# A change to a kernel

A Trainium2 kernel in raw Bass. Each change is traced through the code before it is run; then its result is given, and at the end why.

## The inputs

From the reference program:

~~~python
D_MODEL = 1024
BATCH = 1
SEQ = 512
DEPTH = 1
DEC_BATCH = 8
DEC_SEQ = 4
PAST_LEN = 4096
PAGE_SIZE = 128
MLSTM_WIDTH = D_MODEL // 2
MLSTM_HEADS = 4
MLSTM_DK = MLSTM_WIDTH // MLSTM_HEADS
MLSTM_DV = MLSTM_WIDTH // MLSTM_HEADS
CONV_WIDTH = D_MODEL - MLSTM_WIDTH
CONV_KERNEL = 31
CONV_GROUPS = 8
MIX_WIDTH = MLSTM_WIDTH + CONV_WIDTH
CHUNK = 64
IN_COLS = 4 * MLSTM_WIDTH + 2 * MLSTM_HEADS + 2 * CONV_WIDTH
PEER_HEADS = 8
N_KEYS = 128
N_EXPERTS = N_KEYS * N_KEYS
PEER_TOPK = 16
PEER_KEY_DIM = 256
PEER_HALF = PEER_KEY_DIM // 2
PEER_BLOCK = 256
EPS = 1e-6
kernel_name = 'hymba_mlstm_conformer_peer_step'
_drawn_inputs = setup_inputs
def setup_inputs(seed: int = 0) -> dict:
    key = jax.random.key(seed)
    ks = jax.random.split(key, 24)
    f32 = jnp.float32
    nrm = lambda k, s: jax.random.normal(k, s, dtype=f32)
    x_prompt = nrm(ks[0], (BATCH, SEQ, D_MODEL))
    x_sample = nrm(ks[1], (DEC_BATCH, DEC_SEQ, D_MODEL))
    state_C = 0.1 * nrm(ks[2], (DEPTH, DEC_BATCH, MLSTM_HEADS, MLSTM_DK, MLSTM_DV))
    state_n = 0.5 * nrm(ks[3], (DEPTH, DEC_BATCH, MLSTM_HEADS, MLSTM_DK))
    state_m = nrm(ks[4], (DEPTH, DEC_BATCH, MLSTM_HEADS))
    state_conv = 0.5 * nrm(ks[5], (DEPTH, DEC_BATCH, CONV_KERNEL - 1, CONV_WIDTH))
    norm_mix = 1.0 + 0.02 * nrm(ks[6], (DEPTH, D_MODEL))
    w_in = nrm(ks[7], (DEPTH, D_MODEL, IN_COLS)) * D_MODEL ** -0.5
    b_i = 0.1 * nrm(ks[8], (DEPTH, MLSTM_HEADS))
    b_f = 3.0 + 0.5 * nrm(ks[9], (DEPTH, MLSTM_HEADS))
    b_gates = jnp.concatenate([b_i, b_f], axis=-1)
    w_dw = nrm(ks[10], (DEPTH, CONV_KERNEL, CONV_WIDTH)) * CONV_KERNEL ** -0.5
    b_dw = 0.02 * nrm(ks[11], (DEPTH, CONV_WIDTH))
    gn_gain = 1.0 + 0.02 * nrm(ks[12], (DEPTH, CONV_WIDTH))
    gn_bias = 0.02 * nrm(ks[13], (DEPTH, CONV_WIDTH))
    w_out = nrm(ks[14], (DEPTH, MIX_WIDTH, D_MODEL)) * MIX_WIDTH ** -0.5
    norm_ffn = 1.0 + 0.02 * nrm(ks[15], (DEPTH, D_MODEL))
    w_query = nrm(ks[16], (DEPTH, D_MODEL, PEER_HEADS * PEER_KEY_DIM)) * D_MODEL ** -0.5
    keys1 = nrm(ks[17], (DEPTH, PEER_HEADS, N_KEYS, PEER_HALF)) * PEER_HALF ** -0.5
    keys2 = nrm(ks[18], (DEPTH, PEER_HEADS, N_KEYS, PEER_HALF)) * PEER_HALF ** -0.5
    u_experts = nrm(ks[19], (DEPTH, N_EXPERTS, D_MODEL)) * D_MODEL ** -0.5
    v_experts = 0.1 * nrm(ks[20], (DEPTH, N_EXPERTS, D_MODEL))
    norm_final = 1.0 + 0.02 * nrm(ks[21], (D_MODEL,))
    return {'x_prompt': x_prompt, 'x_sample': x_sample,
            'state_C': state_C, 'state_n': state_n, 'state_m': state_m, 'state_conv': state_conv,
            'norm_mix': norm_mix, 'w_in': w_in, 'b_gates': b_gates, 'w_dw': w_dw, 'b_dw': b_dw,
            'gn_gain': gn_gain, 'gn_bias': gn_bias, 'w_out': w_out, 'norm_ffn': norm_ffn,
            'w_query': w_query, 'keys1': keys1, 'keys2': keys2, 'u_experts': u_experts,
            'v_experts': v_experts, 'norm_final': norm_final}
def setup_inputs(seed=0):
    import zlib
    import numpy as np
    out = dict(_drawn_inputs(seed))
    spreads = {}
    factors = {'b_dw': 3.539, 'gn_gain': 5.921, 'gn_bias': 7.27, 'norm_ffn': 8.0, 'norm_final': 2.741}
    for name, (base, spread) in spreads.items():
        noise = np.random.default_rng([zlib.crc32(name.encode()), seed]).standard_normal(out[name].shape)
        drawn = base * np.exp(spread * noise) if base else spread * noise
        out[name] = __import__('jax').numpy.asarray(drawn.astype(out[name].dtype))
    for name, factor in factors.items():
        out[name] = (out[name] * factor).astype(out[name].dtype)
    return out
~~~

## The kernel

This version passes the check below. Parts that the changes do not touch are left out, as marked.

~~~python
import concourse.bass as bass
from concourse import mybir
from contextlib import ExitStack
D = 1024
KC = D // 128
SEQ, NB, NT = 512, 8, 4
NS = NB * NT
H = 4
CC = 4
TAPS = 31
HIST = TAPS - 1
QC = 16
PH = 8
TOPK = 16
PICKS = PH * TOPK
EPS = 1e-6
NEG = -1e30
LOW = -3e38
PAIRS = [(0, 1, 16, 0), (1, 1, 8, 16), (2, 1, 5, 24), (3, 1, 4, 29), (4, 1, 3, 33), (5, 3, 2, 36), (8, 8, 1, 42)]
CAND = 50
HITS = 8
TILES = [(NS, 0, 0), (128, NS, 0), (128, 0, 1), (128, 128, 1), (128, 256, 1)]
GROUPS = [(0, 1), (2, 3, 4)]
WIDTH = [NS + 128, 384]
GMAX = 384
XN_SLOT = [0, 1, 2, 3, 0]
N_IN, N_OUT = 24, 8
N_W = N_IN + N_OUT + QC
W_SLOTS = 4
KINDS_IN = [("g", c) if h == 0 else ("a", c) for c in range(CC) for h in range(2)] + \
           [(kind, c) for kind in "kqvo" for c in range(H)]
PAUSE = 18
U_SLOTS, V_SLOTS = 8, 4
N_PICK = [PICKS * NS // 128] + [PICKS] * 4
FIRST_PICK = [sum(N_PICK[:t]) for t in range(5)]
BLOCK = 8
LEAD = 4
def pp_jobs():
    jobs = []
    for g, tiles in enumerate(GROUPS):
        jobs += [("xT", t, half) for t in tiles for half in range(2)]
        jobs += [("gate_i", g), ("gate_f", g)]
        jobs += [("in", g, i) for i in range(N_IN)]
        jobs += [("mean", g, c) for c in range(CC)] + [("var", g, c) for c in range(CC)]
        for t in tiles:
            jobs += [("kTr", t), ("hT", t)]
        jobs += [("out", g, j) for j in range(N_OUT)]
        jobs += [("x2T", t, half) for t in tiles for half in range(2)]
        for c in range(QC):
            jobs += [("query", g, c), ("score", g, c)]
    return {name: n for n, name in enumerate(jobs)}
class Steps:
    def __init__(self, engine, sem):
        self.engine, self.sem, self.n = engine, sem, 0
    def __call__(self, ins):
        self.n += 1
        ins.then_inc(self.sem, 1)
    def done(self, but=0):
        if self.n - but > 0:
            self.engine.wait_ge(self.sem, self.n - but)
def build(nc, a, o):
    f32, u32 = mybir.dt.float32, mybir.dt.uint32
    ALU, ACT, AX = mybir.AluOpType, mybir.ActivationFunctionType, mybir.AxisListType
    ds = bass.ds
    J = pp_jobs()
    with ExitStack() as ctx:
        def sb(name, shape, dt=f32):
            return ctx.enter_context(nc.sbuf_tensor(name, shape, dt))
        def sem(name):
            return ctx.enter_context(nc.semaphore(name))
        def view(region_, at, **dims):
            n = 1
            for d in dims.values():
                n *= d
            flat = region_[:, at:at + n]
            if len(dims) == 1:
                return flat
            names = " ".join(dims)
            return flat.rearrange(f"p ({names}) -> p {names}", **dims)
        W = sb("w_ring", [128, W_SLOTS, KC, 128])
        x = sb("x_res", [128, 5, D])
        xn = sb("x_normed", [128, 4, D])
# ... lines 83 to 94 left out
        qry = mixT[:, 0:2, :]
        u_ring = sb("u_ring", [128, U_SLOTS * D])
        v_ring = sb("v_ring", [128, V_SLOTS * D])
        U = [u_ring[:, s * D:(s + 1) * D] for s in range(U_SLOTS)]
        V = [v_ring[:, s * D:(s + 1) * D] for s in range(V_SLOTS)]
# ... lines 100 to 102 left out
        BT = view(v_ring, 3136, h=H, n=NS)
# ... lines 104 to 110 left out
        kw = view(scratch, 1024, h=H, e=128)
        kwS = sigo[0:NS, 2, :, :]
        R = view(scratch, 1536, k=7, n=128)[0:4]
        lf = scratch[0:4, 1536:1536 + GMAX]
        topv = view(scratch, 0, c=QC, k=TOPK)
        topi = view(scratch, 256, c=QC, k=TOPK)
        topf = view(scratch, 512, c=QC, k=TOPK)
        cand = view(scratch, 768, h=PH, c=CAND)
        ceid = view(scratch, 1168, h=PH, c=CAND)
        best = view(scratch, 1568, h=PH, k=TOPK)
        pos = view(scratch, 1696, h=PH, k=TOPK)
        posf = view(scratch, 1824, h=PH, k=TOPK)
        hit = view(scratch, 1952, k=HITS, c=CAND)
        eid = scratch[:, 2352:2480]
        idx = sb("expert_idx", [128, 3, PICKS], u32)
        sub = sb("score_minus_max", [128, 2, PICKS])
        dots = sb("dots", [128, 2, PICKS])
        z = sb("z", [128, 2, PICKS])
        u_idx = sb("u_idx_now", [128, 2, BLOCK], u32)
        v_idx = sb("v_idx_now", [128, 2, BLOCK], u32)
        diag = sb("diag", [128, V_SLOTS, 128])
        ident = sb("ident", [128, 128])
        fold = sb("fold", [128, NS])
        halves = sb("halves", [128, 128])
        negP = sb("neg_prompt", [128, 128])
        negS = sb("neg_sample", [NS, NS])
        sel = sb("sel", [4, H, 128])
        bmask = sb("batch_mask", [NS, NB])
        ones = sb("ones", [128, 1])
        iota_i = sb("iota_i", [128, CAND], mybir.dt.int32)
        iota = sb("iota", [128, CAND])
        zero = sb("zero", [4, 1])
        keepS = sb("keep_sample", [4, NS])
        dropS = sb("drop_sample", [4, NS])
        eps = sb("eps", [128, 1])
        gmix = sb("gain_mix", [128, KC])
        wg = sb("w_gates", [128, KC, 2 * H])
        bi = sb("b_i", [4, 1])
        bf = sb("b_f", [4, 1])
# ... lines 150 to 163 left out
        den = sb("den", [128, H])
        ss = sb("sum_squares", [128, 3, 5])
        rstd = sb("rstd", [128, 3, 5])
        zsum = sb("z_sum", [128, PH])
        credit = sb("credit", [128, 2])
        pp = [ctx.enter_context(nc.psum_tensor(f"pp{i}", [128, 512], f32)) for i in range(2)]
        pa = [ctx.enter_context(nc.psum_tensor(f"pa{i}", [128, 512], f32)) for i in range(4)]
        yps = ctx.enter_context(nc.psum_tensor("y", [128, D], f32))
# ... lines 172 to 174 left out
        DEC, DA, DB, DN = 16, 48, 52, 84
        ld_x = [sem(f"ld_x{t}") for t in range(5)]
        ld_small, ld_keys, ld_state, ld_gains = sem("ld_small"), sem("ld_keys"), sem("ld_state"), sem("ld_gains")
        w_land = [sem(f"w_land{s}") for s in range(W_SLOTS)]
        consts = sem("consts")
        pp_full, pp_free = sem("pp_full"), [sem(f"pp_free{i}") for i in range(2)]
        sumsq1, rstd1, xs_ready = sem("sumsq1"), sem("rstd1"), sem("xs_ready")
        neg_f, log_f = sem("neg_f"), sem("log_f")
        u_ready, centred, squared, normed = sem("u_ready"), sem("centred"), sem("squared"), sem("normed")
        mix_c, conv_done, hist_ready = sem("mix_c"), sem("conv_done"), sem("hist_ready")
        rows_set, rows_exp = sem("rows_set"), sem("rows_exp")
        att_in, att_e, att_w, att_p = sem("att_in"), sem("att_e"), sem("att_w"), sem("att_p")
        att_b, att_a, att_c, att_done = sem("att_b"), sem("att_a"), sem("att_c"), sem("att_done")
        bt_copied, bt_back, vm_ready, cs_new, cs_added = (
            sem("bt_copied"), sem("bt_back"), sem("vm_ready"), sem("cs_new"), sem("cs_added"))
        hs_ready, den_read = sem("hs_ready"), sem("den_read")
        sumsq2, xn_ready = sem("sumsq2"), sem("xn_ready")
        spread_x = sem("spread_x")
        scores_read, picked = sem("scores_read"), sem("picked")
        u_land = [sem(f"u_land{s}") for s in range(U_SLOTS)]
        v_land = [sem(f"v_land{s}") for s in range(V_SLOTS)]
        u_free, v_done, diag_ready = sem("u_free"), sem("v_done"), sem("diag_ready")
        staged = sem("staged")
        z_act, z_ready = sem("z_act"), sem("z_ready")
        sumsq3, y_ready = sem("sumsq3"), sem("y_ready")
        out_s, out_p, out_y = sem("out_s"), sem("out_p"), sem("out_y")
        s_act, s_dve, s_pool = sem("s_act"), sem("s_dve"), sem("s_pool")
        N_CONST = 21
        def filled(eng, job):
            eng.wait_ge(pp_full, J[job] + 1)
        def evacuated(eng, job):
            eng.wait_ge(pp_free[J[job] % 2], J[job] // 2 + 1)
        def bank(job):
            return pp[J[job] % 2]
        def free(job):
            return pp_free[J[job] % 2]
        def weight_job(n):
            g, i = divmod(n, N_W)
            if i < N_IN:
                return "in", g, i
            return ("out", g, i - N_IN) if i < N_IN + N_OUT else ("query", g, i - N_IN - N_OUT)
        block = ctx.enter_context(nc.Block())
        @block.sync
        def _(sp):
            def load_x(t):
                rows = TILES[t][0]
                src = a["x_sample"] if t == 0 else a["x_prompt"][(t - 1) * 128:t * 128, :]
                sp.dma_start(x[0:rows, t, :], src).then_inc(ld_x[t], 16)
            def load_w(n):
                if n >= W_SLOTS:
                    sp.wait_ge(pp_full, J[weight_job(n - W_SLOTS)] + 1)
                sp.dma_start(W[:, n % W_SLOTS, :, :], a["w_all"][n % N_W]).then_inc(w_land[n % W_SLOTS], 16)
            load_x(0)
            load_x(1)
            sp.dma_start(gmix[:, :], a["gain_mix"]).then_inc(ld_small, 16)
            sp.dma_start(wg[:, :, :], a["w_gates"]).then_inc(ld_small, 16)
            sp.dma_start(bi[:, :], a["b_gates"][0:H, :]).then_inc(ld_small, 16)
            sp.dma_start(bf[:, :], a["b_gates"][H:2 * H, :]).then_inc(ld_small, 16)
            for n in range(W_SLOTS):
                load_w(n)
            for dst, name in ((wdw[:, :, :], "w_dw"), (bdw[:, :], "b_dw"), (gng[:, :], "gn_gain"),
                              (gnb[:, :], "gn_bias"), (m0[:, :], "state_m"), (nsm[:, :, :], "state_n"),
                              (us[:, :, :, 0:HIST], "conv_hist")):
                sp.dma_start(dst, a[name]).then_inc(ld_small, 16)
            for t in (2, 3, 4):
                load_x(t)
            sp.dma_start(Cs, a["state_C"]).then_inc(ld_state, 16)
            sp.dma_start(keys[:, :, :], a["keys_T"]).then_inc(ld_keys, 16)
            sp.dma_start(gain[:, :], a["norm_ffn"].broadcast_to([128, D])).then_inc(ld_gains, 16)
            for n in range(W_SLOTS, N_W):
                load_w(n)
            sp.wait_ge(u_ready, 2)
            sp.dma_start(o["conv_s"], us[:, :, :, NT:NT + HIST]).then_inc(out_s, 16)
            sp.wait_ge(cs_added, H)
            sp.dma_start(o["C_s"], Cs).then_inc(out_s, 16)
            sp.dma_start(o["n_s"], nsm[:, :, :]).then_inc(out_s, 16)
            sp.dma_start(o["m_s"], m0[:, :]).then_inc(out_s, 16)
            sp.wait_ge(xn_ready, 1)
            for s in range(1, 4):
                sp.dma_start(xn[NS * s:NS * (s + 1), 0, :], xn[0:NS, 0, :]).then_inc(spread_x, 16)
            for n in range(N_W, 2 * N_W - QC + W_SLOTS):
                load_w(n)
            sp.wait_ge(u_ready, 4)
            sp.dma_start(o["conv_p"], up[:, :, GMAX:GMAX + HIST]).then_inc(out_p, 16)
            sp.wait_ge(att_done, 5)
            sp.dma_start(o["C_p"], Cp[:, :, :]).then_inc(out_p, 16)
            sp.dma_start(o["n_p"], npr[:, :]).then_inc(out_p, 16)
            sp.dma_start(o["m_p"], mprev[:, :]).then_inc(out_p, 16)
            sp.wait_ge(xn_ready, 5)
            sp.dma_start(gain[:, :], a["norm_final"].broadcast_to([128, D])).then_inc(ld_gains, 16)
            for n in range(2 * N_W - QC + W_SLOTS, 2 * N_W):
                load_w(n)
            for t in range(5):
                sp.wait_ge(y_ready, t + 1)
                dst = o["y_s"] if t == 0 else o["y_p"][(t - 1) * 128:t * 128, :]
                sp.dma_start(dst, x[0:TILES[t][0], t, :]).then_inc(out_y, 16)
            sp.wait_ge(out_y, 16 * 5)
            sp.wait_ge(out_s, 16 * 4)
            sp.wait_ge(out_p, 16 * 4)
        @block.gpsimd
        def _(pool):
# ... lines 276 to 282 left out
            def const(ins):
                n_const[0] += 1
                ins.then_inc(consts, 1)
# ... lines 286 to 327 left out
            rings = {"u": (a["u_experts"], u_idx, U, U_SLOTS, u_land, u_free),
                     "v": (a["v_experts"], v_idx, V, V_SLOTS, v_land, v_done)}
            def gathers(*streams):
                n = len(streams)
                base = turns[0]
                blocks = streams[0][3] - streams[0][2]
                with pool.Fori(0, blocks // 2) as i:
                    for h in range(2):
                        for kind, t, lo, _ in streams:
                            src = idx[:, t % 3, :]
                            pool.tensor_copy(rings[kind][1][:, h, :],
                                             src[:, ds(i * 2 * BLOCK + (lo + h) * BLOCK, BLOCK)]).then_inc(staged, 1)
                        pool.wait_ge(staged, i * 2 * n + (base + (h + 1) * n))
                        for r in range(BLOCK):
                            for kind, t, lo, _ in streams:
                                table, now, ring, slots, land, freed = rings[kind]
                                s = r % slots
                                pool.wait_ge(freed, i * 2 * BLOCK + ((lo + h) * BLOCK + r + FIRST_PICK[t] + 1))
                                pool.nop(nofuse=True)
                                pool.indirect_dma_start(
                                    out=ring[s], out_offset=None, in_=table,
                                    in_offset=bass.IndirectOffsetOnAxis(ap=now[:, h, r:r + 1], axis=0)
                                ).then_inc(land[s], 16)
                turns[0] += n * blocks
            pool.wait_ge(out_s, 16 * 4)
            pool.wait_ge(picked, 1)
            gathers(("u", 0, 0, 4))
            gathers(("v", 0, 0, 4))
            pool.wait_ge(picked, 2)
            gathers(("u", 1, 0, 16))
            gathers(("v", 1, 0, LEAD))
            pool.wait_ge(picked, 3)
            gathers(("u", 2, 0, 16 - LEAD), ("v", 1, LEAD, 16))
            gathers(("u", 2, 16 - LEAD, 16))
            for t in range(2, 4):
                pool.wait_ge(picked, t + 2)
                gathers(("u", t + 1, 0, 16), ("v", t, 0, 16))
            gathers(("v", 4, 0, 16))
        @block.tensor
        def _(pe):
            def job(name):
                n = J[name]
                if n >= 2:
                    pe.wait_ge(pp_free[n % 2], n // 2)
                return pp[n % 2]
            def transposes(name, src, rows, cols_of, count):
                p = job(name)
                for i in range(count):
                    ins = pe.transpose(p[:, i * 128:i * 128 + rows], cols_of(src, i), ident[0:rows, 0:rows])
                ins.then_inc(pp_full, 1)
            def weights(n):
                pe.wait_ge(w_land[n % W_SLOTS], 16 * (n // W_SLOTS + 1))
                return W[:, n % W_SLOTS, :, :]
            def project(name, g, n, actT, rows_out):
                w = weights(n)
                p = job(name)
                if rows_out:
                    parts = [(i, TILES[t][0], TILES[t][1]) for i, t in enumerate(GROUPS[g])]
                else:
                    parts = [(0, 128, 0)]
                for i, rows, col in parts:
                    for k in range(KC):
                        if rows_out:
# ... lines 391 to 415 left out
            def project_inputs(g, chunks):
                for i in chunks:
                    project(("in", g, i), g, g * N_W + i, xnT, KINDS_IN[i][0] in "ov")
            def conv_stats(g):
                n = WIDTH[g]
                pe.wait_ge(conv_done, g + 1)
                for c in range(CC):
                    p = job(("mean", g, c))
                    pe.matmul(p[:, 0:n], halves[:, :], cv[:, c, 0:n], start=True, stop=True).then_inc(pp_full, 1)
                for c in range(CC):
                    pe.wait_ge(squared, CC * g + c + 1)
                    p = job(("var", g, c))
                    pe.matmul(p[:, 0:n], halves[:, :], ct[:, c, 0:n], start=True, stop=True).then_inc(pp_full, 1)
            def attention(t):
                rows, col, g = TILES[t]
# ... lines 431 to 489 left out
            def outputs(g):
                pe.wait_ge(mix_c, CC * (g + 1))
                for t in GROUPS[g]:
                    evacuated(pe, ("hT", t))
                for j in range(N_OUT):
                    project(("out", g, j), g, g * N_W + N_IN + j, mixT, True)
            def sample_states(h):
                pe.wait_ge(vm_ready, h + 1)
                if h:
                    pe.wait_ge(cs_added, h)
                for half in range(2):
                    pe.matmul(yps[:, half * 512:(half + 1) * 512], kwS[:, h, :],
                              vm[h % 2][0:NS, 4 * half:4 * half + 4, :].rearrange("p b e -> p (b e)"),
                              start=True, stop=True)
                pe.matmul(pS[:, DN + h * NB:DN + (h + 1) * NB], kwS[:, h, :], bmask[:, :],
                          start=True, stop=True).then_inc(cs_new, 1)
            def queries(g):
                for t in GROUPS[g]:
                    rows = TILES[t][0]
                    pe.wait_ge(xn_ready, t + 1)
                    for half in range(2):
                        transposes(("x2T", t, half), xn, rows,
                                   lambda s, i, t=t, half=half, rows=rows:
                                   s[0:rows, XN_SLOT[t], (4 * half + i) * 128:(4 * half + i + 1) * 128], 4)
# ... lines 514 to 518 left out
                for c in range(QC):
                    project(("query", g, c), g, g * N_W + N_IN + N_OUT + c, xnT, False)
                    p = job(("score", g, c))
                    evacuated(pe, ("query", g, c))
                    for i, t in enumerate(GROUPS[g]):
                        rows, col, _ = TILES[t]
                        low = c // 4 * NS if t == 0 else 0
                        ins = pe.matmul(p[low:low + rows, i * 128:(i + 1) * 128], qry[:, c % 2, col:col + rows], keys[:, c, :],
                                        start=True, stop=True)
                    ins.then_inc(pp_full, 1)
                    if g == 0 and 2 <= c < 2 + 2 * H and c % 2 == 0:
                        sample_states(c // 2 - 1)
            def experts(t):
                rows, _, g = TILES[t]
                if t:
                    pe.wait_ge(y_ready, t)
                for half in range(2):
                    pe.matmul(yps[0:rows, half * 512:(half + 1) * 512], ident[0:rows, 0:rows],
                              x[0:rows, t, half * 512:(half + 1) * 512], start=True, stop=True, skip_group_check=True)
                first = FIRST_PICK[t]
                with pe.Fori(0, N_PICK[t] // BLOCK) as i:
                    for r in range(BLOCK):
                        s = r % V_SLOTS
                        pe.wait_ge(v_land[s], i * (16 * BLOCK // V_SLOTS) + 16 * (first // V_SLOTS + r // V_SLOTS + 1))
                        pe.wait_ge(diag_ready, i * BLOCK + (first + r + 1))
                        for half in range(2):
                            ins = pe.matmul(yps[0:rows, half * 512:(half + 1) * 512], diag[:, s, 0:rows],
                                            V[s][:, half * 512:(half + 1) * 512], start=False, stop=True,
                                            skip_group_check=True)
                        ins.then_inc(v_done, 1)
            pe.wait_ge(consts, N_CONST)
            inputs(0)
            project_inputs(0, range(PAUSE, N_IN))
            evacuated(pe, ("in", 0, N_IN - 1))
            evacuated(pe, ("in", 0, N_IN - 2))
            conv_stats(0)
            attention(0)
            attention(1)
            outputs(0)
            queries(0)
            inputs(1)
            experts(0)
            project_inputs(1, range(PAUSE, N_IN))
# ... lines 562 to 571 left out
        def _(act):
            step = Steps(act, s_act)
            A = act.activation
            def norm1(g):
                for t in GROUPS[g]:
                    rows = TILES[t][0]
                    act.wait_ge(ld_x[t], 16)
                    step.done()
                    step(A(xn[0:rows, XN_SLOT[t] if g == 0 else 2, :], x[0:rows, t, :], ACT.Square, accum_out=ss[0:rows, 0, t:t + 1]))
                step.done()
                lo, hi = GROUPS[g][0], GROUPS[g][-1] + 1
                A(ss[:, 0, lo:hi], ss[:, 0, lo:hi], ACT.Sqrt, bias=eps[:, :], scale=1.0 / D).then_inc(sumsq1, 1)
            def scale_x(g):
                act.wait_ge(rstd1, g + 1)
                for t in GROUPS[g]:
                    rows = TILES[t][0]
                    dst = x4n if t == 4 else xn[0:rows, XN_SLOT[t], :]
                    if t == 4:
                        act.wait_ge(vm_ready, H)
                    A(dst, x[0:rows, t, :], ACT.Copy, scale=rstd[0:rows, 0, t:t + 1]).then_inc(xs_ready, 1)
            def spread_T(name, t, half, gain):
                rows, col, _ = TILES[t]
                job = (name, t, half)
                filled(act, job)
                if gain:
                    for i in range(4):
                        k = 4 * half + i
                        ins = A(xnT[:, k, col:col + rows], bank(job)[:, i * 128:i * 128 + rows], ACT.Copy, scale=gmix[:, k:k + 1])
                else:
                    ins = A(xnT[:, 4 * half:4 * half + 4, col:col + rows],
                            bank(job)[:, :].rearrange("p (i n) -> p i n", i=4)[:, :, 0:rows], ACT.Copy)
                ins.then_inc(free(job), 1)
            def inputs(g):
# ... lines 605 to 611 left out
                for at, (kind, bias) in enumerate((("gate_i", bi), ("gate_f", bf))):
                    job = (kind, g)
                    filled(act, job)
                    A(rowsIF[:, at, 0:n], bank(job)[0:H, 0:n], ACT.Identity, bias=bias[:, :]).then_inc(free(job), 1)
                if g == 0:
                    log_rows(0)
# ... lines 618 to 620 left out
            def log_rows(g):
                n = WIDTH[g]
                act.wait_ge(neg_f, g + 1)
                step(A(lf[:, 0:n], lf[:, 0:n], ACT.Exp))
                step.done()
                A(lf[:, 0:n], lf[:, 0:n], ACT.Ln, bias=1.0).then_inc(log_f, 1)
# ... lines 627 to 654 left out
            def exp_rows(t):
                rows = TILES[t][0]
                nb = NB if t == 0 else 1
                act.wait_ge(rows_set, t + 1)
                step(A(R[:, 3:6, 0:rows], R[:, 3:6, 0:rows], ACT.Exp))
                A(decR[:, 0:nb], decR[:, 0:nb], ACT.Exp).then_inc(rows_exp, 1)
            def mixer(g):
                n = WIDTH[g]
                for c in range(CC):
                    act.wait_ge(centred, CC * g + c + 1)
                    A(ct[:, c, 0:n], cv[:, c, 0:n], ACT.Square).then_inc(squared, 1)
                for c in range(CC):
                    job = ("var", g, c)
                    filled(act, job)
                    A(ct[:, c, 0:n], bank(job)[:, 0:n], ACT.Sqrt, bias=eps[:, :]).then_inc(free(job), 1)
                for c in range(CC):
                    act.wait_ge(normed, CC * g + c + 1)
                    A(mixT[:, CC + c, 0:n], cv[:, c, 0:n], ACT.Silu, bias=gnb[:, c:c + 1], scale=gng[:, c:c + 1]).then_inc(mix_c, 1)
                for t in GROUPS[g]:
                    rows, col, _ = TILES[t]
# ... lines 675 to 687 left out
                for t in GROUPS[g]:
# ... lines 689 to 691 left out
                    if t == 4:
                        act.wait_ge(u_free, U_SLOTS + N_PICK[0])
                    step(A(xn[0:rows, XN_SLOT[t], :], x[0:rows, t, :], ACT.Square, accum_out=ss[0:rows, 1, t:t + 1]))
                    step.done()
                    A(ss[0:rows, 1, t:t + 1], ss[0:rows, 1, t:t + 1], ACT.Sqrt, bias=eps[0:rows, :], scale=1.0 / D).then_inc(sumsq2, 1)
            def queries(g):
                n = WIDTH[g]
# ... lines 699 to 701 left out
                for c in range(QC):
# ... lines 703 to 707 left out
                    if g == 0:
                        part = slice(c // 4 * NS, (c // 4 + 1) * NS)
                        step(A(score[part, 0, c % 4, :], bank(job)[part, 0:128], ACT.Copy))
                        ins = A(score[:, 1, c, :], bank(job)[:, 128:256], ACT.Copy)
                    else:
                        ins = A(score[:, 0:3, c, :], bank(job)[:, 0:384].rearrange("p (t k) -> p t k", t=3), ACT.Copy)
                    ins.then_inc(free(job), 1)
            def gates(t):
                n = N_PICK[t]
                s = sub[:, t % 2, 0:n]
                act.wait_ge(u_free, U_SLOTS + FIRST_PICK[t] + n)
                step(A(s, s, ACT.Exp))
                A(dots[:, t % 2, 0:n], dots[:, t % 2, 0:n], ACT.Gelu).then_inc(z_act, 1)
            def diagonals(t):
                src = fold if t == 0 else ident
                w = NS if t == 0 else 128
                first = FIRST_PICK[t]
                act.wait_ge(z_ready, t + 1)
                with act.Fori(0, N_PICK[t] // BLOCK) as i:
                    for r in range(BLOCK):
                        act.wait_ge(v_done, i * BLOCK + (first + r + 1))
                        A(diag[:, r % V_SLOTS, 0:w], src[:, 0:w], ACT.Copy,
                          scale=z[:, t % 2, ds(i * BLOCK + r, 1)]).then_inc(diag_ready, 1)
            def final(t):
                rows = TILES[t][0]
                act.wait_ge(v_done, V_SLOTS + FIRST_PICK[t] + N_PICK[t])
                step(A(x[0:rows, t, :], yps[0:rows, :], ACT.Square, accum_out=ss[0:rows, 2, t:t + 1]))
                step.done()
                A(ss[0:rows, 2, t:t + 1], ss[0:rows, 2, t:t + 1], ACT.Sqrt, bias=eps[0:rows, :], scale=1.0 / D).then_inc(sumsq3, 1)
            act.wait_ge(consts, N_CONST)
            norm1(0)
            inputs(0)
            exp_rows(0)
            input_chunks(0, range(PAUSE, N_IN))
            norm1(1)
            mixer(0)
            queries(0)
            inputs(1)
            gates(0)
            log_rows(1)
            diagonals(0)
            final(0)
            exp_rows(2)
            input_chunks(1, range(PAUSE, N_IN))
            mixer(1)
# ... lines 753 to 760 left out
        def _(dve):
            step = Steps(dve, s_dve)
            def bc(ap, axis, shape):
                return ap.unsqueeze(axis).broadcast_to(shape)
            def conv(g, pair):
                if g == 0:
                    parts = [(us, slice(0, NS), True), (up, slice(NS, WIDTH[0]), False)]
                else:
                    parts = [(up, slice(0, GMAX), False)]
                for j in range(TAPS):
                    for c in (2 * pair, 2 * pair + 1):
# ... lines 772 to 784 left out
                if pair == 1:
                    step.done()
                    dve.nop(nofuse=True).then_inc(conv_done, 1)
            def root1(g):
                dve.wait_ge(sumsq1, g + 1)
                lo, hi = GROUPS[g][0], GROUPS[g][-1] + 1
                dve.reciprocal(rstd[:, 0, lo:hi], ss[:, 0, lo:hi]).then_inc(rstd1, 1)
            def mixer_first(g):
                n = WIDTH[g]
# ... lines 794 to 818 left out
            def group_norm(g):
                n = WIDTH[g]
                for c in range(CC):
# ... lines 822 to 824 left out
                    step.done()
                    dve.nop(nofuse=True).then_inc(centred, 1)
                    dve.nop(nofuse=True).then_inc(free(job), 1)
                for c in range(CC):
                    evacuated(dve, ("var", g, c))
# ... lines 830 to 871 left out
            def attention(t):
# ... lines 873 to 910 left out
                step.done()
                dve.tensor_tensor(den[0:rows, :], den[0:rows, :], pS[0:rows, DA:DA + H], ALU.add).then_inc(den_read, 1)
                step(dve.tensor_tensor(num[0:rows, :, :], num[0:rows, :, :],
                                       pA[0:rows, :].rearrange("p (h e) -> p h e", h=H), ALU.add))
# ... lines 915 to 926 left out
                if t == 0:
                    step.done()
                    dve.nop(nofuse=True).then_inc(att_done, 1)
                    return
                step(dve.tensor_tensor(npr[:, :], npr[:, :], dec[:, :], ALU.mult))
# ... lines 932 to 937 left out
                step.done()
                dve.nop(nofuse=True).then_inc(att_done, 1)
            def sample_states():
                def masked(h):
                    dve.tensor_tensor(vm[h % 2][0:NS], bc(v[0:NS, 0, h, :], 1, [NS, NB, 128]),
                                      bc(bmask[:, :], 2, [NS, NB, 128]), ALU.mult).then_inc(vm_ready, 1)
                masked(0)
                for h in range(H):
# ... lines 946 to 955 left out
                    dve.tensor_tensor(Cs[:, h, :, :].rearrange("p b e -> p (b e)"),
                                      Cs[:, h, :, :].rearrange("p b e -> p (b e)"), yps[:, :], ALU.add).then_inc(cs_added, 1)
            def residual(g, j):
                job = ("out", g, j)
                filled(dve, job)
                span = slice(j * 128, (j + 1) * 128)
                if g == 0:
                    step(dve.tensor_tensor(x[0:NS, 0, span], x[0:NS, 0, span], bank(job)[0:NS, 0:128], ALU.add))
                    ins = dve.tensor_tensor(x[:, 1, span], x[:, 1, span], bank(job)[:, 128:256], ALU.add)
                else:
                    ins = dve.tensor_tensor(x[:, 2:5, span], x[:, 2:5, span],
                                            bank(job)[:, 0:384].rearrange("p (t e) -> p t e", t=3), ALU.add)
                ins.then_inc(free(job), 1)
            def norm2(t):
                rows = TILES[t][0]
                dve.wait_ge(sumsq2, t + 1)
                step(dve.reciprocal(rstd[0:rows, 1, t:t + 1], ss[0:rows, 1, t:t + 1]))
                step.done()
                if t == 0:
                    dve.wait_ge(ld_gains, 16)
                dve.scalar_tensor_tensor(out=xn[0:rows, XN_SLOT[t], :], in0=x[0:rows, t, :], scalar=rstd[0:rows, 1, t:t + 1],
                                         in1=gain[0:rows, :], op0=ALU.mult, op1=ALU.mult).then_inc(xn_ready, 1)
            def top_lists(t, part):
                g = TILES[t][2]
                s = score[:, t - GROUPS[g][0]]
# ... lines 981 to 1001 left out
            def candidates(t):
# ... lines 1003 to 1037 left out
                step.done()
            def experts_of(t, part):
                half = N_PICK[t] // TOPK // 2
                for h in range(half * part, half * (part + 1)):
# ... lines 1042 to 1048 left out
                if part == 1:
                    dve.tensor_copy(idx[:, t % 3, 0:N_PICK[t]], eid[:, 0:N_PICK[t]]).then_inc(picked, 1)
                    dve.wait_ge(picked, t + 1)
            def routing(t):
                return ([lambda p=p: top_lists(t, p) for p in range(4 if t else 1)] + [lambda: candidates(t)] +
                        [lambda p=p: experts_of(t, p) for p in range(2)])
            def dot_products(t, lo, hi):
                first = FIRST_PICK[t]
                if t == 0:
                    dve.wait_ge(spread_x, 48)
                    dve.wait_ge(xn_ready, 1)
                with dve.Fori(lo, hi) as i:
                    for r in range(BLOCK):
                        dve.wait_ge(u_land[r], i * 16 + 16 * (first // BLOCK + 1))
                        dve.scalar_tensor_tensor(out=U[r], in0=U[r], scalar=1.0, in1=xn[:, XN_SLOT[t], :],
                                                 op0=ALU.mult, op1=ALU.mult,
                                                 accum_out=dots[:, t % 2, ds(i * BLOCK + r, 1)]).then_inc(u_free, 1)
            def half_block(t, block, half):
                first = FIRST_PICK[t] + block * BLOCK
                for r in range(4 * half, 4 * half + 4):
                    pick = block * BLOCK + r
                    dve.wait_ge(u_land[r], 16 * (first // BLOCK + 1))
                    dve.scalar_tensor_tensor(out=U[r], in0=U[r], scalar=1.0, in1=xn[:, XN_SLOT[t], :],
                                             op0=ALU.mult, op1=ALU.mult,
                                             accum_out=dots[:, t % 2, pick:pick + 1]).then_inc(u_free, 1)
            def gates(t):
                n = N_PICK[t]
                nh = n // TOPK
                s = sub[:, t % 2, 0:n].rearrange("p (h k) -> p h k", k=TOPK)
                zt = z[:, t % 2, 0:n]
                dve.wait_ge(z_act, t + 1)
                if t >= 2:
                    dve.wait_ge(diag_ready, FIRST_PICK[t - 1])
                step(dve.tensor_reduce(zsum[:, 0:nh], s, AX.X, ALU.add))
                step.done()
                step(dve.reciprocal(zsum[:, 0:nh], zsum[:, 0:nh]))
                step.done()
                step(dve.tensor_tensor(zt.rearrange("p (h k) -> p h k", k=TOPK), s, bc(zsum[:, 0:nh], 2, [128, nh, TOPK]), ALU.mult))
                step.done()
                dve.tensor_tensor(zt, zt, dots[:, t % 2, 0:n], ALU.mult).then_inc(z_ready, 1)
            def final(t):
                rows = TILES[t][0]
                dve.wait_ge(sumsq3, t + 1)
                if t == 0:
                    dve.wait_ge(ld_gains, 32)
                step(dve.reciprocal(rstd[0:rows, 2, t:t + 1], ss[0:rows, 2, t:t + 1]))
                step.done()
                dve.scalar_tensor_tensor(out=x[0:rows, t, :], in0=yps[0:rows, :], scalar=rstd[0:rows, 2, t:t + 1],
                                         in1=gain[0:rows, :], op0=ALU.mult, op1=ALU.mult).then_inc(y_ready, 1)
            dve.wait_ge(consts, N_CONST)
            dve.memset(credit[:, 0:1], 0.0).then_inc(u_free, U_SLOTS)
            dve.memset(credit[:, 1:2], 0.0).then_inc(v_done, V_SLOTS)
            root1(0)
            dve.wait_ge(ld_small, 16 * 11)
            mixer_first(0)
            root1(1)
            dve.tensor_copy(up[:, :, 0:HIST], up[:, :, 128:128 + HIST]).then_inc(hist_ready, 1)
            group_norm(0)
            for t in GROUPS[0]:
                attention(t)
            for j in range(N_OUT):
                residual(0, j)
            for t in GROUPS[0]:
                norm2(t)
            sample_states()
            for part in routing(0):
                part()
            lists, rest = routing(1)[0:4], routing(1)[4:]
            for part in lists:
                part()
            dot_products(0, 0, N_PICK[0] // BLOCK)
            for part in rest:
                part()
            gates(0)
            mixer_first(1)
            dot_products(1, 0, 1)
            group_norm(1)
            for i, t in enumerate(GROUPS[1]):
                attention(t)
                dot_products(1, i + 1, i + 2)
            for j in range(N_OUT):
                residual(1, j)
                half_block(1, 4 + j // 2, j % 2)
            for t in GROUPS[1]:
                norm2(t)
            final(0)
            lists, rest = routing(2)[0:4], routing(2)[4:]
            dot_products(1, 8, 11)
            lists[0]()
            dot_products(1, 11, 14)
            lists[1]()
            dot_products(1, 14, 16)
            gates(1)
            for part in lists[2:] + rest:
                part()
            for t in range(2, 5):
                parts = routing(t + 1) if t < 4 else []
                for i in range(8):
                    dot_products(t, 2 * i, 2 * i + 2)
                    if i < len(parts):
                        parts[i]()
                gates(t)
                final(t - 1)
            final(4)
def kernel(x_prompt, x_sample, state_C, state_n, state_m, state_conv, norm_mix, w_in, b_gates, w_dw, b_dw,
           gn_gain, gn_bias, w_out, norm_ffn, w_query, keys1, keys2, u_experts, v_experts, norm_final):
    import numpy as np
    import concourse.bacc as bacc
    from concourse.bass_utils import run_bass_kernel_spmd
    def chunks(w):
        k, n = w.shape
        return w.reshape(k // 128, 128, n // 128, 128).transpose(2, 1, 0, 3)
    w = H * 128
    wi = w_in[0]
    part = {"q": wi[:, 0:w], "k": wi[:, w:2 * w], "v": wi[:, 2 * w:3 * w], "o": wi[:, 3 * w:4 * w],
            "a": wi[:, 4 * w + 2 * H:4 * w + 2 * H + w], "g": wi[:, 4 * w + 2 * H + w:]}
    part = {name: chunks(p) for name, p in part.items()}
    w_all = np.concatenate([np.stack([part[kind][c] for kind, c in KINDS_IN]), chunks(w_out[0]), chunks(w_query[0])])
    chan = lambda p: p.reshape(CC, 128).T
    ins = {
        "x_sample": x_sample.reshape(NS, D), "x_prompt": x_prompt[0],
        "w_all": w_all,
        "w_gates": wi[:, 4 * w:4 * w + 2 * H].reshape(KC, 128, 2 * H).transpose(1, 0, 2),
        "b_gates": b_gates[0].reshape(2 * H, 1),
        "gain_mix": norm_mix[0].reshape(KC, 128).T,
        "w_dw": w_dw[0].reshape(TAPS, CC, 128).transpose(2, 1, 0),
        "b_dw": chan(b_dw[0]), "gn_gain": chan(gn_gain[0]), "gn_bias": chan(gn_bias[0]),
        "state_C": state_C[0].transpose(2, 1, 0, 3), "state_n": state_n[0].transpose(2, 1, 0), "state_m": state_m[0].T,
        "conv_hist": state_conv[0].reshape(NB, HIST, CC, 128).transpose(3, 2, 0, 1),
        "keys_T": np.stack([keys1[0], keys2[0]], axis=1).reshape(QC, 128, 128).transpose(2, 0, 1),
        "norm_ffn": norm_ffn[0:1], "norm_final": norm_final.reshape(1, D),
        "u_experts": u_experts[0], "v_experts": v_experts[0],
    }
    outs = {"y_p": (SEQ, D), "y_s": (NS, D), "C_p": (128, H, 128), "n_p": (128, H), "m_p": (H, 1),
            "conv_p": (128, CC, HIST), "C_s": (128, H, NB, 128), "n_s": (128, H, NB), "m_s": (H, NB),
            "conv_s": (128, CC, NB, HIST)}
    nc = bacc.Bacc("TRN2", target_bir_lowering=False, num_devices=1)
    ins = {name: np.ascontiguousarray(p) for name, p in ins.items()}
    a = {name: nc.dram_tensor(f"in_{name}", p.shape, mybir.dt.from_np(p.dtype), kind="ExternalInput").ap()
         for name, p in ins.items()}
    o = {name: nc.dram_tensor(f"out_{name}", shape, mybir.dt.float32, kind="ExternalOutput").ap()
         for name, shape in outs.items()}
    build(nc, a, o)
    res = run_bass_kernel_spmd(nc, [{f"in_{name}": p for name, p in ins.items()}], core_ids=[0]).results[0]
    r = {name: np.asarray(res[f"out_{name}"]) for name in outs}
    return (r["y_p"].reshape(1, SEQ, D), r["y_s"].reshape(NB, NT, D),
            np.ascontiguousarray(r["C_p"].transpose(1, 0, 2))[None, None],
            np.ascontiguousarray(r["n_p"].T)[None, None],
            r["m_p"].reshape(1, 1, H),
            np.ascontiguousarray(r["conv_p"].transpose(2, 1, 0)).reshape(1, 1, HIST, CC * 128),
            np.ascontiguousarray(r["C_s"].transpose(2, 1, 0, 3))[None],
            np.ascontiguousarray(r["n_s"].transpose(2, 1, 0))[None],
            np.ascontiguousarray(r["m_s"].T)[None],
            np.ascontiguousarray(r["conv_s"].transpose(2, 3, 1, 0)).reshape(1, NB, HIST, CC * 128))
~~~

## The check

Each version is built for the chip and then run in the instruction-level simulator with its race detector on. The run must end, and the outputs must be finite and agree with the reference within bounds. A version can fail by a data race, a semaphore race, a deadlock, NaN or inf, wrong values, a read of memory that it has not written, or a refusal by the build. The simulator fills memory that was never written with NaN and refuses most reads of bytes that still belong to an earlier tile.

## Change 1, to the kernel above

~~~diff
--- before.py
+++ after.py
@@ -34,7 +34,10 @@
 N_PICK = [PICKS * NS // 128] + [PICKS] * 4
 FIRST_PICK = [sum(N_PICK[:t]) for t in range(5)]
 BLOCK = 8
+LAST_PE, LAST_DVE = 12, 4
 LEAD = 4
+def pe_picks(t):
+    return N_PICK[t] * LAST_PE // 16 if t == 4 else N_PICK[t]
 def pp_jobs():
     jobs = []
     for g, tiles in enumerate(GROUPS):
@@ -126,8 +129,10 @@
         sub = sb("score_minus_max", [128, 2, PICKS])
         dots = sb("dots", [128, 2, PICKS])
         z = sb("z", [128, 2, PICKS])
+        acc = xn[:, 1, :]
         u_idx = sb("u_idx_now", [128, 2, BLOCK], u32)
         v_idx = sb("v_idx_now", [128, 2, BLOCK], u32)
+        last_idx = sb("v_idx_last", [128, 2 * BLOCK], u32)
         diag = sb("diag", [128, V_SLOTS, 128])
         ident = sb("ident", [128, 128])
         fold = sb("fold", [128, NS])
@@ -194,10 +199,11 @@
         u_land = [sem(f"u_land{s}") for s in range(U_SLOTS)]
         v_land = [sem(f"v_land{s}") for s in range(V_SLOTS)]
         u_free, v_done, diag_ready = sem("u_free"), sem("v_done"), sem("diag_ready")
-        staged = sem("staged")
+        staged, last_sum = sem("staged"), sem("last_sum")
         z_act, z_ready = sem("z_act"), sem("z_ready")
         sumsq3, y_ready = sem("sumsq3"), sem("y_ready")
         out_s, out_p, out_y = sem("out_s"), sem("out_p"), sem("out_y")
+        share = sem("share")
         s_act, s_dve, s_pool = sem("s_act"), sem("s_dve"), sem("s_pool")
         N_CONST = 21
         def filled(eng, job):
@@ -362,7 +368,27 @@
             for t in range(2, 4):
                 pool.wait_ge(picked, t + 2)
                 gathers(("u", t + 1, 0, 16), ("v", t, 0, 16))
-            gathers(("v", 4, 0, 16))
+            v_first, u_first = FIRST_PICK[4], FIRST_PICK[4] + N_PICK[4]
+            src = idx[:, 4 % 3, :]
+            with pool.Fori(0, N_PICK[4] // 16) as i:
+                pool.tensor_copy(last_idx[:, 0:8], src[:, ds(i * 16, 8)]).then_inc(staged, 1)
+                pool.tensor_copy(last_idx[:, 8:16], src[:, ds(i * 16 + 8, 8)]).then_inc(staged, 1)
+                pool.wait_ge(staged, i * 2 + (turns[0] + 2))
+                n_pe, n_dve = 0, 0
+                for r in range(16):
+                    if r % 4 == 3:
+                        pool.wait_ge(u_free, i * LAST_DVE + (u_first + n_dve + 1 + U_SLOTS - LAST_DVE))
+                        out, land = U[n_dve], u_land[n_dve]
+                        n_dve += 1
+                    else:
+                        s = n_pe % V_SLOTS
+                        pool.wait_ge(v_done, i * LAST_PE + (v_first + n_pe + 1))
+                        out, land = V[s], v_land[s]
+                        n_pe += 1
+                    pool.nop(nofuse=True)
+                    pool.indirect_dma_start(
+                        out=out, out_offset=None, in_=a["v_experts"],
+                        in_offset=bass.IndirectOffsetOnAxis(ap=last_idx[:, r:r + 1], axis=0)).then_inc(land, 16)
         @block.tensor
         def _(pe):
             def job(name):
@@ -536,11 +562,12 @@
                     pe.matmul(yps[0:rows, half * 512:(half + 1) * 512], ident[0:rows, 0:rows],
                               x[0:rows, t, half * 512:(half + 1) * 512], start=True, stop=True, skip_group_check=True)
                 first = FIRST_PICK[t]
-                with pe.Fori(0, N_PICK[t] // BLOCK) as i:
-                    for r in range(BLOCK):
+                turn = LAST_PE if t == 4 else BLOCK
+                with pe.Fori(0, pe_picks(t) // turn) as i:
+                    for r in range(turn):
                         s = r % V_SLOTS
-                        pe.wait_ge(v_land[s], i * (16 * BLOCK // V_SLOTS) + 16 * (first // V_SLOTS + r // V_SLOTS + 1))
-                        pe.wait_ge(diag_ready, i * BLOCK + (first + r + 1))
+                        pe.wait_ge(v_land[s], i * (16 * turn // V_SLOTS) + 16 * (first // V_SLOTS + r // V_SLOTS + 1))
+                        pe.wait_ge(diag_ready, i * turn + (first + r + 1))
                         for half in range(2):
                             ins = pe.matmul(yps[0:rows, half * 512:(half + 1) * 512], diag[:, s, 0:rows],
                                             V[s][:, half * 512:(half + 1) * 512], start=False, stop=True,
@@ -723,15 +750,20 @@
                 w = NS if t == 0 else 128
                 first = FIRST_PICK[t]
                 act.wait_ge(z_ready, t + 1)
-                with act.Fori(0, N_PICK[t] // BLOCK) as i:
-                    for r in range(BLOCK):
-                        act.wait_ge(v_done, i * BLOCK + (first + r + 1))
+                turn = LAST_PE if t == 4 else BLOCK
+                with act.Fori(0, pe_picks(t) // turn) as i:
+                    for r in range(turn):
+                        pick = r + r // 3 if t == 4 else r
+                        act.wait_ge(v_done, i * turn + (first + r + 1))
                         A(diag[:, r % V_SLOTS, 0:w], src[:, 0:w], ACT.Copy,
-                          scale=z[:, t % 2, ds(i * BLOCK + r, 1)]).then_inc(diag_ready, 1)
+                          scale=z[:, t % 2, ds(i * (16 if t == 4 else BLOCK) + pick, 1)]).then_inc(diag_ready, 1)
             def final(t):
                 rows = TILES[t][0]
-                act.wait_ge(v_done, V_SLOTS + FIRST_PICK[t] + N_PICK[t])
-                step(A(x[0:rows, t, :], yps[0:rows, :], ACT.Square, accum_out=ss[0:rows, 2, t:t + 1]))
+                act.wait_ge(v_done, V_SLOTS + FIRST_PICK[t] + pe_picks(t))
+                if t == 4:
+                    act.wait_ge(last_sum, 1)
+                src = acc if t == 4 else yps
+                step(A(x[0:rows, t, :], src[0:rows, :], ACT.Square, accum_out=ss[0:rows, 2, t:t + 1]))
                 step.done()
                 A(ss[0:rows, 2, t:t + 1], ss[0:rows, 2, t:t + 1], ACT.Sqrt, bias=eps[0:rows, :], scale=1.0 / D).then_inc(sumsq3, 1)
             act.wait_ge(consts, N_CONST)
@@ -1086,6 +1118,21 @@
                 step(dve.tensor_tensor(zt.rearrange("p (h k) -> p h k", k=TOPK), s, bc(zsum[:, 0:nh], 2, [128, nh, TOPK]), ALU.mult))
                 step.done()
                 dve.tensor_tensor(zt, zt, dots[:, t % 2, 0:n], ALU.mult).then_inc(z_ready, 1)
+            def last_rows():
+                dve.memset(acc, 0.0).then_inc(share, 1)
+                dve.wait_ge(z_ready, 5)
+                land = (FIRST_PICK[4] + N_PICK[4]) // U_SLOTS
+                with dve.Fori(0, N_PICK[4] // 16) as i:
+                    for r in range(LAST_DVE):
+                        dve.wait_ge(u_land[r], i * 16 + 16 * (land + 1))
+                        dve.wait_ge(share, i * LAST_DVE + (r + 1))
+                        dve.scalar_tensor_tensor(out=acc, in0=U[r], scalar=z[:, 0, ds(i * 16 + 4 * r + 3, 1)],
+                                                 in1=acc, op0=ALU.mult, op1=ALU.add).then_inc(share, 1)
+                        dve.wait_ge(share, i * LAST_DVE + (r + 2))
+                        dve.nop(nofuse=True).then_inc(u_free, 1)
+                dve.wait_ge(v_done, V_SLOTS + FIRST_PICK[4] + pe_picks(4))
+                dve.wait_ge(share, 1 + N_PICK[4] * LAST_DVE // 16)
+                dve.tensor_tensor(acc, acc, yps[:, :], ALU.add).then_inc(last_sum, 1)
             def final(t):
                 rows = TILES[t][0]
                 dve.wait_ge(sumsq3, t + 1)
@@ -1093,7 +1140,8 @@
                     dve.wait_ge(ld_gains, 32)
                 step(dve.reciprocal(rstd[0:rows, 2, t:t + 1], ss[0:rows, 2, t:t + 1]))
                 step.done()
-                dve.scalar_tensor_tensor(out=x[0:rows, t, :], in0=yps[0:rows, :], scalar=rstd[0:rows, 2, t:t + 1],
+                src = acc if t == 4 else yps
+                dve.scalar_tensor_tensor(out=x[0:rows, t, :], in0=src[0:rows, :], scalar=rstd[0:rows, 2, t:t + 1],
                                          in1=gain[0:rows, :], op0=ALU.mult, op1=ALU.mult).then_inc(y_ready, 1)
             dve.wait_ge(consts, N_CONST)
             dve.memset(credit[:, 0:1], 0.0).then_inc(u_free, U_SLOTS)
@@ -1143,12 +1191,15 @@
                 part()
             for t in range(2, 5):
                 parts = routing(t + 1) if t < 4 else []
-                for i in range(8):
-                    dot_products(t, 2 * i, 2 * i + 2)
-                    if i < len(parts):
-                        parts[i]()
+                at = 0
+                for part, end in zip(parts, (2, 3, 5, 7, 8, 10, 11)):
+                    dot_products(t, at, end)
+                    part()
+                    at = end
+                dot_products(t, at, N_PICK[t] // BLOCK)
                 gates(t)
                 final(t - 1)
+            last_rows()
             final(4)
 def kernel(x_prompt, x_sample, state_C, state_n, state_m, state_conv, norm_mix, w_in, b_gates, w_dw, b_dw,
            gn_gain, gn_bias, w_out, norm_ffn, w_query, keys1, keys2, u_experts, v_experts, norm_final):
~~~

### Trace

1. Hunks in order.
   - Constants `LAST_PE, LAST_DVE = 12, 4` and `pe_picks(t)`: 96 for t = 4, otherwise `N_PICK[t]`.
   - `acc = xn[:, 1, :]` aliases slot 1 of `xn`; `last_idx` is [128, 16] u32, 64 bytes per partition.
   - New semaphores `last_sum` and `share`.
   - Pool: `gathers(("v", 4, 0, 16))` becomes a loop of 8 trips with 16 gathers each, 12 into `V`, 4 into `U[0..3]`.
   - PE `experts`: turn of 12 for t = 4. ACT `diagonals`: the same turn, with a pick mapping. ACT `final`: reads `acc` for t = 4.
   - DVE: `last_rows()`, `final` with `acc`, and a new interleaving of `dot_products` with routing parts.

2. Constants. `N_PICK = [32,128,128,128,128]`, since 128*32//128 = 32. `FIRST_PICK = [0,32,160,288,416]`. So `v_first` = 416 and `u_first` = 544. `pe_picks(4)` = 128*12//16 = 96.

3. Pool staging. `turns[0]` adds n*blocks per call: 4+4+16+4, then 2*12 = 24, then 4, then 32+32, total 120. The new loop waits `staged >= i*2 + 122`. Each trip adds 2, so the first wait is 122 and the last 136. Do the copies overwrite `last_idx` while an earlier gather still reads its indices? Trip i+1 copies into `last_idx[:, 0:8]` right after the issue of r = 15 of trip i. In the passing `gathers`, `now[:, h, :]` has two halves, and a half is rewritten after the other half's 8 gathers are issued. There the rewrite of half h at trip i+1 follows waits on `freed` for the other half's picks: with V_SLOTS = 4, pick p waits for v_done of pick p-4, which implies that gather p-4 landed.

4. The same test for the new loop. The last gathers before the trip i+1 copy are r = 8..15. The copy to columns 0:8 needs gathers r = 0..7 of trip i complete. PE gathers in r = 0..7: r = 0,1,2,4,5,6 (n_pe 0..5). U gathers: r = 3,7 (n_dve 0,1). At r = 14, n_pe = 11 waits `v_done >= i*12 + 416 + 12`. With the credit of 4, that means 416 + 12i + 8 picks done, so n_pe 0..7 of the trip landed. That covers r = 0..6. U: at r = 15, n_dve = 3 waits `u_free >= 4i + 544 + 4 + 4`, that is 8 credit plus 544 + 4i, so only the U gathers of earlier trips are consumed. Gathers r = 3 and r = 7 of trip i, into `U[0]` and `U[1]`, are not covered by any `u_free` wait before the copy of trip i+1.

5. Does that matter? The copy to columns 0:8 at trip i+1 writes columns 3 and 7, which the gathers at r = 3 and r = 7 of trip i read as offsets. The instruction between them is none: the first `pool.tensor_copy` of trip i+1 has no wait before it. When is the offset operand read? The Trainium skill's DMA page says SWDGE descriptors are computed by Q7 cores on GpSimd, so a gather's indices may be consumed during descriptor generation rather than during data movement; it does not say when the offset operand counts as read. So the question is whether a same-queue DMA's read of `last_idx` is ordered before a later Pool write.

6. Evidence in the passing code on this point. In `gathers`, the u stream has 8 slots: gather u pick p waits `u_free >= p + 1` with credit 8, thus pick p-8 consumed. Staging half h of the next trip comes after the other half's 8 gathers, whose last waits for the last pick of half h. So half h's u gathers are all completed before its rewrite. For v, more so. With two streams the same holds. The double-buffered layout with h therefore keeps every index column complete before its rewrite, and the base code never depends on issue order alone. The new loop does depend on it for the second copy below.

7. Second copy, columns 8:16 at trip i+1. It directly follows the first copy, with no wait. Gathers r = 8..15 of trip i: n_pe 6..11 and n_dve 2,3. Covered: n_pe up to 7, so r = 8 and r = 9 only. Gathers r = 10, 12, 13, 14 and U gathers r = 11, 15 are merely issued. r = 15 is issued immediately before the copies. So the write of `last_idx[:, 15]` has only issue order behind the gather that reads `last_idx[:, 15:16]`. An asynchronous offset read would race here on every schedule, in the first trip to second trip transition.

8. `u_free` accounting. DVE dot products raise it once per pick: 8 credit + 544 after all. Trip 0 r = 3 waits 544+0+1+4 = 549; the credit total is 552, so it passes once pick 541 is consumed. U[0] held picks at r = 0, the last being 536 and consumed at 8+537 = 545. U[3] waits 552, U[3] last at pick 539. Safe. Trip 1 U[0]: waits 553, the increment by the `nop` after trip 0's U[0]. Right. ACT `gates(4)` waits `u_free >= 8+416+128 = 552`, met only when all dots are done, as `last_rows` nops come after `z_ready` 5. No dilution.

9. `u_land`. 544//8 = 68 landings per slot, 16*68 = 1088; wait `i*16 + 1104`. U slots 0..3 each land once per trip. Correct. Does Pool's DMA into U[0] start before other semaphore users finish? No, ordered by `u_free`.

10. `v_land`, PE. first//4 = 104; trip step 16*12//4 = 48; r//4 gives 0..2. Slot s gets 3 landings per trip. Correct. `v_done` at Pool: `i*12 + 416 + n_pe + 1` with credit 4. Correct. ACT `diagonals`: picks r + r//3 give 0,1,2,4,5,6,8,9,10,12,13,14, matching Pool's order; DVE column `i*16 + 4r + 3`. `z[:, 0]` is t%2 = 0 for t = 4. Correct.

11. `acc` = `xn` slot 1. `XN_SLOT` = [0,1,2,3,0]; tile 1's dots are over long before, and tile 4 uses slot 0. ACT `norm1(1)` uses slot 2. Slot 1 last readers are DVE dots for t = 1 and PE x2T; PE's read precedes queries(0). PE finished it before the DVE routing through `scores_read`-type chains. The memset is fp32 and legal. `share`: 1 after memset, r+1 and r+2 waits per step, final 33 = 1+32. Correct, single engine.

12. `acc + yps`: DVE waits `v_done >= 4+416+96 = 516`. Beyond the credit of 4, only PE raises it, in order. One PSUM input. ACT `final(4)` waits `last_sum`, reads `acc`, writes x tile 4; PE read x in the seed matmuls, before `v_done`. DVE's `final(4)` reads `acc` after `sumsq3`. yps covers 128 rows. `final(3)` on DVE runs before `last_rows`, raising `y_ready` 4, so PE can start `experts(4)`. No cycle.

13. DVE interleave. ends (2,3,5,7,8,10,11) for 7 parts, then to 16: all 16 blocks covered. For t = 4, `at` = 0 runs 0..16. Could the moved parts deadlock? `picked` t+2 now comes after block 11 rather than 14; Pool gathers u for t+1 only afterwards, and the dots of t were all issued in an earlier call. The experts_of write to `idx[:, (t+1)%3]` collides with tile t-2's indices; its v gathers were issued in calls before u(t). Dots for t block at 11 imply Pool issued most of that call, u(t) with v(t-1), after v(t-2) staging. For t = 2 the slot is idx 0, tile 0, done. Closed.

14. Back to the `last_idx` finding. Space grows by 64 bytes and the total cannot be formed. The wait pattern in base code protects the index buffer through completion, and the new code drops the second half. On a detector that treats a DMA's offset operand as read until the DMA completes, columns 10 to 15 race. The Pool copy in trip 1 is the first hit, certain on every schedule, since no wait separates it from the gather at r = 15. The remaining arithmetic closes everywhere, so the forecast is a data race on `last_idx`, with a pass the alternative if the indices count as read at issue.

Verdict before the run: it fails with a data race (chance of passing: 36 in 100).

### Result

The version failed with a data race.

~~~text
RaceCondition: Single-core race (core 0)
WRITE(v_idx_last) without proper synchronization with prior op READ(v_idx_last) that updates v_land0 to 1712, but this WRITE only waited on v_land0 >= 1696.
Prior Instruction I-1978 :  PL DMACopy out=[dt.float32@v_ring_set:[[4096, 128], [1, 1024]]] in=[dt.float32@in_v_experts_set:[[1024, 16384], [1, 1024]], dt.uint32@v_idx_last_set+10:[[16, 128], [1, 1]], R[Pool_last_index_1976]] queue=qPoolDynamic mode=Copy oob_is_err=True cce_op=AluOpType.bypass single_packet=False ant_dge_precooked=False  update:S[v_land0]+=16
Current Instruction I-1886 :  PL TensorCopy out=[dt.uint32@v_idx_last_set+8:[[16, 128], [1, 8]]] in=[dt.uint32@expert_idx_set:R[Pool_tmp_1891][[384, 128], [1, 8]]]  update:S[staged]++1
~~~

## Why change 1 failed

Another version passed the same check. Against the failing version:

~~~diff
--- before.py
+++ after.py
@@ -371,11 +371,12 @@
             v_first, u_first = FIRST_PICK[4], FIRST_PICK[4] + N_PICK[4]
             src = idx[:, 4 % 3, :]
             with pool.Fori(0, N_PICK[4] // 16) as i:
-                pool.tensor_copy(last_idx[:, 0:8], src[:, ds(i * 16, 8)]).then_inc(staged, 1)
-                pool.tensor_copy(last_idx[:, 8:16], src[:, ds(i * 16 + 8, 8)]).then_inc(staged, 1)
-                pool.wait_ge(staged, i * 2 + (turns[0] + 2))
                 n_pe, n_dve = 0, 0
                 for r in range(16):
+                    if r % BLOCK == 0:
+                        pool.wait_ge(u_free, i * LAST_DVE + (u_first + U_SLOTS - LAST_DVE // 2 + n_dve))
+                        pool.tensor_copy(last_idx[:, r:r + BLOCK], src[:, ds(i * 16 + r, BLOCK)]).then_inc(staged, 1)
+                        pool.wait_ge(staged, i * 2 + (turns[0] + r // BLOCK + 1))
                     if r % 4 == 3:
                         pool.wait_ge(u_free, i * LAST_DVE + (u_first + n_dve + 1 + U_SLOTS - LAST_DVE))
                         out, land = U[n_dve], u_land[n_dve]
~~~

The message pairs the trip 1 copy into `last_idx[:, 8:16]` with trip 0's gather at r = 10. That gather reads column 10 and is n_pe = 8, the third landing in `V[0]`: 104 earlier landings make 1664, so it brings `v_land0` to 1712. The last `v_done` wait, at n_pe = 11, is for 428. Less the credit of 4, it proves eight picks of trip 0, hence only `v_land0` 1696. The checker's rule, from the message, is that a gather reads its offsets until its landing increment. Nothing orders that before the copy.

By the same arithmetic columns 11 to 15 are open too; the message names only column 10 (others not run).

The passing kernel's `gathers` alternated halves `h`, so eight later gathers' `freed` waits proved the old half landed.

The repair moves the second copy to r = 8. There the n_pe = 5 wait of trip 1, 434, proves 14 picks, all twelve of trip 0. The added `u_free` waits are 554 at r = 0 (U gathers r = 3 and 7 consumed) and 556 at r = 8 (all four). This cures it.

On a chip, harm is unclear: Q7 cores build the descriptors and Pool instructions are no barrier between cores.

The trace in hindsight. The forecast was right. Step 7 decided it, listing r = 10 among the gathers that are "merely issued"; steps 5 and 14 left open when offsets count as read, which the message settles for the checker.

Step 4, "That covers r = 0..6", miscounts: n_pe 0..7 are r = 0, 1, 2, 4, 5, 6, 8, 9.

Step 5, "The instruction between them is none", is false: eight gathers, r = 8 to 15, stand between r = 7 and the copy.

Step 8, "once pick 541 is consumed", is false in its own zero-based count: 549 less 8 is 541 picks, the last being 540.

Step 11, "PE's read precedes queries(0)", is false: the x2T transposes that read `xn` stand inside PE's `queries`, at its start. The step also rested partly on a guess, "`scores_read`-type chains", in left-out lines.

To carry over. When a double-buffered index tile for gathers is replaced by one refilled each loop trip, take the last wait before each refill, subtract the credit, and check that it proves every gather reading those columns has landed.
